# A change to a kernel

A Trainium2 kernel in raw Bass. Each change is traced through the code before it is run; then its result is given, and at the end why.

## The inputs

From the reference program:

~~~python
D_MODEL = 2048
BATCH = 1
SEQ = 512
DEPTH = 1
RNN_WIDTH = D_MODEL // 2
RNN_BLOCKS = 16
RNN_BLOCK_DIM = RNN_WIDTH // RNN_BLOCKS
CONV_WIDTH = 4
LRU_C = 8.0
N_HEADS = 8
HEAD_DIM = 128
ATTN_WIDTH = N_HEADS * HEAD_DIM
IDX_HEADS = 16
IDX_DIM = 64
INDEX_TOPK_MAX = 256
Q_BLOCK = 64
D_FF = 4 * D_MODEL
NORM_EPS = 1e-6
SPLITS = (RNN_WIDTH, RNN_WIDTH, ATTN_WIDTH, ATTN_WIDTH, ATTN_WIDTH,
          IDX_HEADS * IDX_DIM, IDX_DIM, IDX_HEADS, D_MODEL, D_MODEL)
D_IN = sum(SPLITS)
SPLIT_OFFSETS = tuple(int(o) for o in np.cumsum(SPLITS)[:-1])
kernel_name = 'hybrid_rglru_dsa_gated_block'
_drawn_inputs = setup_inputs
def setup_inputs(seed: int = 0) -> dict:
    key = jax.random.key(seed)
    ks = jax.random.split(key, 20)
    f32 = jnp.float32
    def nrm(k, shape, fan_in):
        return jax.random.normal(k, shape, f32) * (fan_in ** -0.5)
    x = jax.random.normal(ks[0], (BATCH, SEQ, D_MODEL), f32)
    norm_mix_g = 1.0 + 0.02 * jax.random.normal(ks[1], (DEPTH, D_MODEL), f32)
    w_in = nrm(ks[2], (DEPTH, D_MODEL, D_IN), D_MODEL)
    conv_w = nrm(ks[3], (DEPTH, CONV_WIDTH, RNN_WIDTH), CONV_WIDTH)
    conv_b = 0.02 * jax.random.normal(ks[4], (DEPTH, RNN_WIDTH), f32)
    w_rg_r = nrm(ks[5], (DEPTH, RNN_BLOCKS, RNN_BLOCK_DIM, RNN_BLOCK_DIM), RNN_BLOCK_DIM)
    b_rg_r = 0.02 * jax.random.normal(ks[6], (DEPTH, RNN_WIDTH), f32)
    w_rg_i = nrm(ks[7], (DEPTH, RNN_BLOCKS, RNN_BLOCK_DIM, RNN_BLOCK_DIM), RNN_BLOCK_DIM)
    b_rg_i = 0.02 * jax.random.normal(ks[8], (DEPTH, RNN_WIDTH), f32)
    u = jax.random.uniform(ks[9], (DEPTH, RNN_WIDTH), f32, 0.9, 0.999)
    a0 = u ** (1.0 / LRU_C)
    lru_lambda = jnp.log(a0) - jnp.log1p(-a0)
    w_branch_rnn = nrm(ks[10], (DEPTH, RNN_WIDTH, D_MODEL), RNN_WIDTH)
    w_branch_attn = nrm(ks[11], (DEPTH, ATTN_WIDTH, D_MODEL), ATTN_WIDTH)
    w_out = nrm(ks[12], (DEPTH, D_MODEL, D_MODEL), D_MODEL)
    norm_mlp_g = 1.0 + 0.02 * jax.random.normal(ks[13], (DEPTH, D_MODEL), f32)
    w_mlp_up = nrm(ks[14], (DEPTH, D_MODEL, D_FF), D_MODEL)
    w_mlp_down = nrm(ks[15], (DEPTH, D_FF, D_MODEL), D_FF)
    norm_final_g = 1.0 + 0.02 * jax.random.normal(ks[16], (D_MODEL,), f32)
    return {'x': x, 'norm_mix_g': norm_mix_g, 'w_in': w_in, 'conv_w': conv_w,
            'conv_b': conv_b, 'w_rg_r': w_rg_r, 'b_rg_r': b_rg_r, 'w_rg_i': w_rg_i,
            'b_rg_i': b_rg_i, 'lru_lambda': lru_lambda, 'w_branch_rnn': w_branch_rnn,
            'w_branch_attn': w_branch_attn, 'w_out': w_out, 'norm_mlp_g': norm_mlp_g,
            'w_mlp_up': w_mlp_up, 'w_mlp_down': w_mlp_down, 'norm_final_g': norm_final_g}
def setup_inputs(seed=0):
    import zlib
    import numpy as np
    out = dict(_drawn_inputs(seed))
    spreads = {}
    factors = {'b_rg_r': 48.384, 'b_rg_i': 36.994, 'norm_mlp_g': 3.154, 'norm_final_g': 8.465}
    for name, (base, spread) in spreads.items():
        noise = np.random.default_rng([zlib.crc32(name.encode()), seed]).standard_normal(out[name].shape)
        drawn = base * np.exp(spread * noise) if base else spread * noise
        out[name] = __import__('jax').numpy.asarray(drawn.astype(out[name].dtype))
    for name, factor in factors.items():
        out[name] = (out[name] * factor).astype(out[name].dtype)
    return out
~~~

## The kernel

This version passes the check below. Parts that the changes do not touch are left out, as marked.

~~~python
import numpy as np
import concourse.bass as bass
from concourse import mybir
F32 = mybir.dt.float32
F32R = mybir.dt.float32r
ACT = mybir.ActivationFunctionType
ALU = mybir.AluOpType
AX = mybir.AxisListType
P = 128
S = 512
D = 2048
RNN = D // 2
HEADS = 8
HD = 128
# ... lines 15 to 20 left out
TT = S // P
KD = D // P
# ... lines 23 to 30 left out
IKW = IDX_DIM + IDX_HEADS
# ... lines 32 to 41 left out
KP = KD // 2
# ... lines 43 to 58 left out
HALVES = [slice(0, IDX_DIM), slice(IDX_DIM, 2 * IDX_DIM)]
CHUNK_W = [P * (t + 1) for t in range(TT)]
CHUNK_O = [sum(CHUNK_W[:t]) for t in range(TT)]
PACKED = sum(CHUNK_W)
# ... lines 63 to 70 left out
class Semaphores:
    def __init__(self, nc):
# ... lines 73 to 123 left out
        self.lru_v = nc.alloc_semaphore("lru_v")
        self.lru_a = nc.alloc_semaphore("lru_a")
        self.scores_ready = nc.alloc_semaphore("scores_ready")
        self.biased = nc.alloc_semaphore("biased")
        self.negmax = nc.alloc_semaphore("negmax")
        self.exped = nc.alloc_semaphore("exped")
# ... lines 130 to 135 stand in the diff
        self.yb_hi = nc.alloc_semaphore("yb_hi")
        self.yb_lo = nc.alloc_semaphore("yb_lo")
        self.mix_ok = nc.alloc_semaphore("mix_ok")
        self.mix_hi = nc.alloc_semaphore("mix_hi")
        self.mix_lo = nc.alloc_semaphore("mix_lo")
        self.h_sp = nc.alloc_semaphore("h_sp")
# ... lines 142 to 183 left out
def hybrid_block(nc, x, g_mix, w_in, conv_w, conv_b, w_r, b_r, w_i, b_i, lam, w_br, w_ba, w_out,
# ... lines 185 to 187 left out
    def at(name, kb, shape, dt):
        return nc.alloc_sbuf_tensor_at(name, shape, dt, offset=BASE + int(kb * KB))
# ... lines 190 to 196 left out
    R3, R4 = 112, 144
# ... lines 198 to 201 left out
    score = at("score", R3 + 20, [P, PACKED - P], F32)
    work = at("work", R3 + 24.5, [P, PACKED - P], F32)
    dist = at("dist", R3 + 29, [P, S], F32)
    mix = at("mix", R3, [P, KD, S], F32)
    junk1 = at("junk1", R4, [P, D], F32)
    diag = at("diag", R4 + 16.125, [P, TT, P], F32)
    ones = at("ones", R4 + 18.125, [P, P], F32)
    rbuf = at("rbuf", R4 + 33, [P, 4, S], F32)
    ikw = at("ikw", R4 + 41, [P, S], F32)
    ikd = at("ikd", R4 + 43, [P, S], F32)
    rx = at("rx", R4, [P, KR, RXW], F32)
    yahi = at("yahi", R4, [P, KR, RXW], F32R)
    rg = at("rg", R4 + 16.125, [P, KR, S], F32)
    yalo = at("yalo", R4 + 16.125, [P, KR, S], F32R)
    lru = {n: at(f"lru_{n}", R4 + 32.125 + 4 * k, [P, 2, S], F32)
           for k, n in enumerate(["xc", "rr", "ii", "aa", "th"])}
    xclo = at("xclo", R4 + 48.125, [P, 2, S], F32R)
    bdhi = at("bdhi", R3 + 28, [P, 2, 2, P], F32R)
    bdlo = at("bdlo", R3 + 30, [P, 2, 2, P], F32R)
    yb = at("yb", R4, [P, KR, S], F32)
    khi = at("khi", R4 + 16, [P, 2, S], F32R)
    klo = at("klo", R4 + 20, [P, 2, S], F32R)
    qhi = at("qhi", R4 + 24, [P, 2, S], F32R)
# ... lines 225 to 232 stand in the diff
    h = at("h", R4, [P, TT, D], F32)
    sqjunk = at("sqjunk", 140, [P, S], F32)
    ga_tmp = at("ga_tmp", R4 + 56, [P, 2, S], F32)
    HALF = S // 2
    hs = [at(f"hs{k}", 190 + 7 * k, [P, 7, HALF], F32) for k in range(2)]
    sum_at = {0: 112, 1: 126, 2: 176, 3: 48, 4: 80, 7: 32}
# ... lines 239 to 276 left out
    par_rows = at("par_rows", R4 + 54.5, [PR_ROWS, P], F32)
    bd = at("bd", R4 + 52.5, [P, 2, 2, P], F32)
# ... lines 279 to 282 left out
    abias = at("abias", top - 5.0, [P, PACKED], F32)
# ... lines 284 to 293 left out
    stream = [nc.alloc_psum_tensor(f"stream{b}", [P, S], F32) for b in range(4)]
    aux = [nc.alloc_psum_tensor(f"aux{b}", [P, S], F32) for b in range(4)]
    bank = stream + aux
    turned = bank[1:7]
# ... lines 298 to 323 left out
    def up_bank(u, j):
        return bank[4 * (u % 2) + "ABC".index(AT[j])]
    def halves(b):
        return b[:].rearrange("p (c n) -> p c n", c=2)
    def dn_buf(g, n):
        return 0 if isinstance(g, int) and g == 0 else 1 - n
    def dn_landed(g, n):
        if isinstance(g, int) and g == 0:
# ... lines 332 to 338 left out
    def dn_bank(n, j, r):
        return bank[4 * n + r] if AT[j] == "A" else bank[(2 if AT[j] == "B" else 3) + 4 * r]
# ... lines 341 to 345 left out
    def _(sp):
        def load(n, slot, dst, src):
            if not isinstance(n, int) or n >= 2:
                sp.wait_ge(s.lo_ready, n - 1)
            sp.dma_start(dst, src).then_inc(raw_in[slot], 16)
        def blocks(n, cols, src, k0=0, units=4, j0=0):
            for j in range(j0, units):
                load(n + j, (U_IQRX + j) % 2, four(raw[(U_IQRX + j) % 2]),
                     src[:, k0 + 4 * j:k0 + 4 * j + 4, cols])
# ... lines 355 to 362 left out
        blocks(U_IQRX, bass.ds(C_IQ, 512), w_in_k, units=1)
# ... lines 364 to 385 left out
        def up_load(i, u, first):
# ... lines 387 to 389 left out
            elif u == 0:
                sp.wait_ge(s.lo_ready, U_ML - 1)
                sp.dma_start(up_b[k][:], w_up_k[:, 1, :, bass.ds(256 * i, 256)]).then_inc(s.up_b[k], 16)
                sp.wait_ge(s.lo_ready, U_ML)
                sp.dma_start(up_a[k][:], w_up_k[:, 0, :, bass.ds(256 * i, 256)]).then_inc(s.up_a[k], 16)
# ... lines 395 to 399 left out
            sp.dma_start(up_a[k][:], w_up_k[:, 0, :, bass.ds(256 * i, 256)]).then_inc(s.up_a[k], 16)
            sp.dma_start(up_b[k][:], w_up_k[:, 1, :, bass.ds(256 * i, 256)]).then_inc(s.up_b[k], 16)
# ... lines 402 to 417 left out
        def dn_load(dst, sem, st, half, c):
            sp.dma_start(dst[:], w_down_k[:, half, bass.ds(4 * (st[0]), 4), dn_cols(st[1], c)]).then_inc(sem, 16)
# ... lines 420 to 427 left out
        def load_sums(g, q):
            sp.dma_start(dsum[q][:].bitcast(F32).rearrange("p c i n -> p (c i n)"),
                         sums_d[bass.ds(g, 1), q].rearrange("a p c i n -> (a p) (c i n)")).then_inc(s.dn_s[q], 16)
# ... lines 431 to 451 left out
        def dn_loads(g, n, more, first=False):
# ... lines 453 to 477 left out
        def dn_group(g, more, first=False):
# ... lines 479 to 494 left out
    def _(pool):
# ... lines 496 to 551 left out
        def hid_sums(i, a21):
            pool.wait_ge(s.up_sq, 2 * i + 4)
            pool.tensor_tensor(hraw[:, S1], a21[:], hraw[:, A22], ALU.subtract).then_inc(s.hs_add, 1)
            pool.tensor_tensor(hraw[:, S3], hraw[:, A11], a21[:], ALU.subtract).then_inc(s.hs_add, 1)
            pool.wait_ge(s.hs_add, 4 * i + 1)
            pool.tensor_tensor(hraw[:, S2], hraw[:, S1], hraw[:, A11], ALU.subtract).then_inc(s.hs_add, 1)
# ... lines 558 to 608 left out
    def _(act):
        act.dma_start(par_rows[PR_GMIX:PR_GMIX + 16, :],
                      g_mix[0].rearrange("(c p) -> c p", p=P)).then_inc(s.gmix_in, 16)
        for row, src, n in ((PR_GMLP, g_mlp[0], 16), (PR_CB, conv_b[0], 8),
                            (PR_BR, b_r[0], 8), (PR_BI, b_i[0], 8), (PR_LAM, lam[0], 8)):
            act.dma_start(par_rows[row:row + n, :], src.rearrange("(c p) -> c p", p=P)).then_inc(s.par_in, 16)
        act.dma_start(par_rows[PR_CW:PR_CW + 32, :],
                      conv_w[0].rearrange("j (c p) -> (j c) p", p=P)).then_inc(s.par_in, 16)
        def hi(n, slot, landed, width=2048):
# ... lines 618 to 620 left out
            nc.scalar.copy(whi[slot][:, 0:width], raw[slot][:, 0:width]).then_inc(s.hi_ready, 1)
# ... lines 622 to 627 left out
        nc.scalar.copy(par[:, 0:KD], bank[0][:, 0:KD]).then_inc(s.par_ok, 1)
        act.wait_ge(s.par_ok, 1)
        for c in range(KD):
            if c == 1:
                act.wait_ge(s.ikw_in, 16)
                nc.scalar.copy(whi[0][:, 0:KP * IKW], raw[0][:, 0:KP * IKW]).then_inc(s.ikw_hi, 1)
            if c == 8:
                act.wait_ge(raw_in[0], 16)
                nc.scalar.copy(whi[0][:, KP * IKW:KD * IKW], raw[0][:, KP * IKW:KD * IKW]).then_inc(s.hi_ready, 1)
                act.wait_ge(s.par_t, 2)
                nc.scalar.copy(par[:, KD:PR_ROWS], bank[0][:, KD:PR_ROWS]).then_inc(s.par_ok, 1)
# ... lines 639 to 653 left out
        def keys():
            act.wait_ge(s.rsb_t, 1)
            nc.scalar.copy(rs_b[:], aux[1][:]).then_inc(s.rsb_ok, 1)
            act.wait_ge(s.drained, 1)
            act.dma_start(ikd[IDX_DIM:2 * IDX_DIM, :], ikw[0:IDX_DIM, :]).then_inc(s.ikd_in, 16)
            nc.scalar.copy(ikhi[0:IDX_DIM, :], ikw[0:IDX_DIM, :]).then_inc(s.ik_hi, 1)
        def keys_again():
# ... lines 661 to 663 left out
            nc.scalar.copy(ikhi[IDX_DIM:P, :], ikd[IDX_DIM:P, :]).then_inc(s.ik_hi, 1)
# ... lines 665 to 680 left out
        for i in range(2):
            for j in range(8):
# ... lines 683 to 686 left out
                for q in range(4):
                    if j == 3:
                        act.wait_ge(s.quarter, 4 * (U_IQRX + 3) + q + 1 + 32 * i)
                        for e in range(2):
                            nc.scalar.copy(iq[HALVES[e], q, e, P:S], stream[q][HALVES[e], P:S]).then_inc(s.iq_hi, 1)
# ... lines 692 to 697 left out
        for i in range(2):
# ... lines 699 to 702 left out
            for q in range(4):
                act.wait_ge(s.quarter, 4 * (U_RG + 3) + q + 1 + 16 * i)
                nc.scalar.copy(rg[:, 4 * i + q], stream[q][:]).then_inc(s.drained, 1)
# ... lines 706 to 712 left out
        for i in range(4):
# ... lines 714 to 718 left out
            nc.scalar.copy(bdhi[:], bd[:]).then_inc(s.lru_hi, 1)
            for j in range(2):
                act.wait_ge(s.lru_v, lru_dve(i, "conv3", j))
                nc.scalar.copy(yahi[:, 2 * i + j, 0:S], lru["xc"][:, j]).then_inc(s.lru_hi, 1)
            for j in range(2):
                act.wait_ge(s.lru_mm, 2 * i + j + 1)
                nc.scalar.activation(lru["rr"][:, j], aux[2 * j][:], ACT.Sigmoid, bias=par[:, bass.ds(PR_BR + 2 * i + j, 1)]).then_inc(s.lru_a, 1)
            for j in range(2):
                nc.scalar.activation(lru["ii"][:, j], aux[2 * j + 1][:], ACT.Sigmoid, bias=par[:, bass.ds(PR_BI + 2 * i + j, 1)]).then_inc(s.lru_a, 1)
            for j in range(2):
                act.wait_ge(s.lru_a, lru_act(i, "r", j))
                nc.scalar.activation(lru["aa"][:, j], lru["rr"][:, j], ACT.Exp, scale=nsp8[:, bass.ds(2 * i + j, 1)]).then_inc(s.lru_a, 1)
            for j in range(2):
                nc.scalar.activation(lru["th"][:, j], lru["rr"][:, j], ACT.Tanh, scale=sp8[:, bass.ds(2 * i + j, 1)]).then_inc(s.lru_a, 1)
# ... lines 733 to 736 left out
            for j in range(2):
                act.wait_ge(s.lru_v, lru_dve(i, "y", j))
                nc.scalar.copy(yahi[:, bass.ds(2 * i + j, 1), 0:S].rearrange("p a n -> p (a n)"), lru["xc"][:, j]).then_inc(s.lru_a, 1)
            next_hi(U_GA, 4, i, 3)
            for q in range(4):
                act.wait_ge(s.quarter, 4 * (U_GA + 3) + q + 1 + 16 * i)
                nc.scalar.copy(mix[:, 4 * i + q], stream[q][:]).then_inc(s.drained, 1)
# ... lines 744 to 748 left out
        def exp_of(H, j):
            act.wait_ge(s.negmax, 4 * H + 4)
            for t in range(TT):
                o = CHUNK_O[t]
                v = sm[:, j, o:o + CHUNK_W[t]]
                nc.scalar.activation(v, v, ACT.Exp, bias=smneg[:, 4 * j + t:4 * j + t + 1],
                                     accum_out=smsum[:, 4 * j + t:4 * j + t + 1]).then_inc(s.exped, 1)
        def pt_copy(H, banks=(2, 3, 4)):
# ... lines 757 to 762 stand in the diff
            nc.scalar.copy(dst, bank[5 + j][:]).then_inc(s.yb_done, 1)
        def head_hi(p, j, dst, scale):
# ... lines 765 to 771 stand in the diff
                exp_of(2 * (p - 1), 0)
                exp_of(2 * (p - 1) + 1, 1)
# ... lines 774 to 783 stand in the diff
                yb_copy(p - 1, 1)
        for i in range(2):
# ... lines 786 to 802 stand in the diff
                yb_copy(3, 1)
                act.wait_ge(s.yb_done, HEADS)
                for c in range(KR):
                    nc.scalar.copy(ybhi[:, c], yb[:, c]).then_inc(s.yb_hi, 1)
            next_hi(U_GB, 6, i, 3)
            for q in range(4):
                act.wait_ge(s.drained, B_GB + q + 1 + 8 * i)
                nc.scalar.activation(gb[:, q], gb[:, q], ACT.Sigmoid).then_inc(s.gb_sig, 1)
            next_hi(U_GB, 6, i, 4)
            if last:
                for c in range(KD - 4):
                    act.wait_ge(s.mix_ok, c + 1)
                    nc.scalar.copy(mhi[:, c], mix[:, c]).then_inc(s.mix_hi, 1)
            next_hi(U_GB, 6, i, 5)
        gate_b(0, True, False)
        with act.Fori(1, 3) as i:
            gate_b(i, False, False)
        gate_b(3, False, True)
        for c in range(KD - 4, KD):
            act.wait_ge(s.mix_ok, c + 1)
            nc.scalar.copy(mhi[:, c], mix[:, c]).then_inc(s.mix_hi, 1)
        def sum_raw(k):
# ... lines 825 to 828 left out
            for q, src, c in ((A11, x1[:, 0:HALF], 0), (A22, x2[:, HALF:S], 1), (A12, x2[:, 0:HALF], 1)):
                nc.scalar.activation(hs[k % 2][:, q], src, ACT.Copy,
                                     scale=par[:, PR_GMLP + 2 * k + c:PR_GMLP + 2 * k + c + 1]).then_inc(s.st_raw, 1)
        def sum_hi(k):
            act.wait_ge(s.st_add, 4 * k + 4)
            nc.scalar.copy(shi[k], hs[k % 2][:]).then_inc(s.st_hi, 1)
        def sum_hi_parts(k, parts, adds):
            act.wait_ge(s.st_add, adds)
            nc.scalar.copy(shi[k][:, parts], hs[k % 2][:, parts]).then_inc(s.st_hi, 1)
        def squares(c, tiles=(0, 1, 2, 3), done=0):
            for e, t in enumerate(tiles):
# ... lines 840 to 846 left out
        for i in range(4):
            for j in range(4):
# ... lines 849 to 852 left out
                if i == 3 and j == 2:
                    act.wait_ge(s.quarter, 4 * U_ML - 4)
                    act.wait_ge(s.up_a[0], 16)
                    nc.scalar.copy(uwhi[0][:], up_parts(0)[4][0]).then_inc(s.up_hi, 1)
# ... lines 857 to 865 left out
        def up_act(g, u, first):
# ... lines 867 to 871 left out
            for j in range(4 if first else 0, 7):
                act.wait_ge(s.up_mm, n + j + 1)
                if j == 1 and not first:
                    act.wait_ge(s.up_c, 3 * i)
                    nc.scalar.copy(snap["U3"][:], a_old).then_inc(s.up_snap, 1)
                if j == 3 and not first:
                    nc.scalar.activation(c21[:], a_old, ACT.Relu).then_inc(s.up_snap, 1)
                if j == 4 and not first:
                    act.wait_ge(s.up_c, 3 * i + 1)
                    nc.scalar.copy(snap["P1"][:], a).then_inc(s.up_snap, 1)
                if j == 5:
                    act.wait_ge(s.up_c, 3 * i + 3)
                    nc.scalar.copy(state_q[:], c).then_inc(s.up_snap, 1)
                if j == 6:
                    act.wait_ge(s.up_c, 3 * i + 2)
                    nc.scalar.copy(snap["U2"][:], a).then_inc(s.up_snap, 1)
# ... lines 888 to 893 left out
                nc.scalar.copy(uwhi[(7 * u + j) % 4][:], parts[j]).then_inc(s.up_hi, 1)
# ... lines 895 to 901 left out
        def hid_relu(g, u):
            i = 4 * g + u - 1
            begun = not isinstance(i, int) or i >= 1
# ... lines 905 to 909 left out
            a21 = h21_last if isinstance(i, int) and i == PAIRS - 1 else h21
            nc.scalar.activation(a21[:], c21[:], ACT.Square).then_inc(s.up_sq, 1)
        def hid_square(g, u):
            i = 4 * g + u - 1
            begun = not isinstance(i, int) or i >= 1
# ... lines 915 to 918 left out
        def hid_hi(g, u):
            i = 4 * g + u - 1
            act.wait_ge(s.hs_add, 4 * i + 4)
            if not isinstance(i, int) or i >= 1:
                act.wait_ge(s.hs_sph[u % 2], 32 * g + 16 * ((u - 2) // 2 + 1))
            nc.scalar.copy(hhi[:], hraw[:]).then_inc(s.hs_hi, 1)
        def first_part(j):
            nc.scalar.copy(uwhi[j][:], up_parts(0)[4][j]).then_inc(s.up_hi, 1)
# ... lines 927 to 941 left out
        nc.scalar.copy(snap["P1"][:], up_bank(0, 0)[:, 0:HALF]).then_inc(s.up_snap, 1)
# ... lines 943 to 965 left out
        def dn_act(g, n, first, last, begins=False):
            st = 2 * g + n
            for m in range(14):
# ... lines 969 to 973 left out
                if first and m == 1:
                    act.wait_ge(s.up_c, 3 * PAIRS)
                    nc.scalar.copy(snap["U3"][:], up_bank(3, 0)[:, 0:HALF]).then_inc(s.up_snap, 1)
# ... lines 977 to 1001 left out
                nc.scalar.copy(dhi[m % 7][:], parts[j]).then_inc(s.dn_hi, 1)
# ... lines 1003 to 1055 left out
    def _(dve):
        V = nc.vector
        def lo(n, slot, width=2048):
            dve.wait_ge(s.hi_ready, n + 1)
            V.tensor_tensor(wlo[slot][:, 0:width], raw[slot][:, 0:width], whi[slot][:, 0:width].bitcast(F32),
                            ALU.subtract).then_inc(s.lo_ready, 1)
# ... lines 1062 to 1065 left out
        for c in range(KD):
            if c == 1:
                dve.wait_ge(s.ikw_hi, 1)
                V.tensor_tensor(wlo[0][:, 0:KP * IKW], raw[0][:, 0:KP * IKW], whi[0][:, 0:KP * IKW].bitcast(F32),
                                ALU.subtract).then_inc(s.ikw_lo, 1)
            if c == 8:
                dve.wait_ge(s.hi_ready, 1)
                V.tensor_tensor(wlo[0][:, KP * IKW:KD * IKW], raw[0][:, KP * IKW:KD * IKW],
                                whi[0][:, KP * IKW:KD * IKW].bitcast(F32), ALU.subtract).then_inc(s.lo_ready, 1)
# ... lines 1075 to 1077 left out
            V.scalar_tensor_tensor(out=ulo[:, c], in0=turned[c % 6][:], scalar=par[:, PR_GMIX + c:PR_GMIX + c + 1],
                                   in1=uhi[:, c].bitcast(F32), op0=ALU.mult, op1=ALU.subtract).then_inc(s.feat_lo, 1)
# ... lines 1080 to 1090 left out
        def lam_op(ins):
            n_lam[0] += 1
            ins.then_inc(s.lam_step, 1)
# ... lines 1094 to 1117 left out
        def keys_lo():
            for k, src in enumerate((ikw, ikd)):
                half = slice(IDX_DIM * k, IDX_DIM * k + IDX_DIM)
                dve.wait_ge(s.ik_hi, k + 1)
                V.tensor_tensor(iklo[half, :], src[half, :], ikhi[half, :].bitcast(F32),
                                ALU.subtract).then_inc(s.ik_lo, 1)
# ... lines 1124 to 1136 left out
        for i in range(2):
            for j in range(8):
# ... lines 1139 to 1144 left out
                if j == 3:
                    for q in range(4):
                        for e in range(2):
                            dve.wait_ge(s.iq_hi, 8 * i + 2 * q + e + 1)
                            ins = V.tensor_tensor(iq[HALVES[1 - e], q, e, P:S], stream[q][HALVES[e], P:S],
                                                  iq[HALVES[e], q, e, P:S].bitcast(F32), ALU.subtract)
                        ins.then_inc(s.drained, 1)
# ... lines 1152 to 1158 left out
        def tk(ins):
            step[0] += 1
            ins.then_inc(s.topk_step, 1)
# ... lines 1162 to 1183 left out
        def one(t, i, j, a=0, b=S):
            return t[:, bass.ds(2 * i + j, 1), a:b].rearrange("p a n -> p (a n)")
        with dve.Fori(0, 4) as i:
            next_lo(U_GA, 4, i, 0)
            for j in range(2):
                V.tensor_scalar(xc[:, j], one(rx, i, j, PAD - 3, RXW - 3), par[:, bass.ds(PR_CW + 2 * i + j, 1)],
                                par[:, bass.ds(PR_CB + 2 * i + j, 1)], ALU.mult, ALU.add).then_inc(s.lru_v, 1)
            for k in range(1, 4):
                for j in range(2):
                    dve.wait_ge(s.lru_v, lru_dve(i, f"conv{k - 1}", j))
                    V.scalar_tensor_tensor(out=xc[:, j], in0=one(rx, i, j, PAD - 3 + k, RXW - 3 + k),
                                           scalar=par[:, bass.ds(PR_CW + 8 * k + 2 * i + j, 1)], in1=xc[:, j],
# ... lines 1196 to 1198 left out
            V.tensor_tensor(bdlo[:], bd[:], bdhi[:].bitcast(F32), ALU.subtract).then_inc(s.lru_lo, 1)
            for j in range(2):
                dve.wait_ge(s.lru_hi, 3 * i + j + 2)
                V.tensor_tensor(xclo[:, j], xc[:, j], one(yahi, i, j).bitcast(F32), ALU.subtract).then_inc(s.lru_lo, 1)
# ... lines 1203 to 1222 left out
            for j in range(2):
                dve.wait_ge(s.lru_a, lru_act(i, "hi", j))
                V.tensor_tensor(one(yalo, i, j), xc[:, j], one(yahi, i, j).bitcast(F32), ALU.subtract).then_inc(s.lru_v, 1)
            dve.wait_ge(s.lru_v, lru_dve(i, "lo", 1))
            next_lo(U_GA, 4, i, 3)
        with dve.Fori(0, 4) as i:
# ... lines 1229 to 1231 left out
            for q in range(4):
                m = mix[:, bass.ds(4 * i + q, 1)].rearrange("p a n -> p (a n)")
# ... lines 1234 to 1236 left out
        def soft(H, j):
            dve.wait_ge(s.scores_ready, H + 1)
            for t in range(TT):
                b, c = place[t]
                o, n = CHUNK_O[t], CHUNK_W[t]
                V.scalar_tensor_tensor(out=sm[:, j, o:o + n], in0=abias[:, o:o + n],
                                       scalar=slopes[:, bass.ds(H, 1)], in1=bank[b + 3 * j][:, c:c + n],
                                       op0=ALU.mult, op1=ALU.add).then_inc(s.biased, 1)
            for t in range(TT):
                o, n = CHUNK_O[t], CHUNK_W[t]
                dve.wait_ge(s.biased, 4 * H + t + 1)
                V.tensor_reduce(smneg[:, 4 * j + t:4 * j + t + 1], sm[:, j, o:o + n], AX.X, ALU.max,
                                negate=True).then_inc(s.negmax, 1)
        def quotient(H, j):
            dve.wait_ge(s.exped, 4 * H + 4)
            V.reciprocal(sminv[:, 4 * j:4 * j + 4], smsum[:, 4 * j:4 * j + 4]).then_inc(s.recip, 1)
            dve.wait_ge(s.recip, H + 1)
# ... lines 1254 to 1257 left out
        def kq_parts(p, j, first, hi_t, lo_t, scale, again=True):
            for m in range(2):
                dve.wait_ge(s.quarter, 4 * (U_KQ + j) + 2 * m + 2 + 16 * p)
                if again:
                    dve.wait_ge(s.kq_lo, 4 * p + first + m - 1)
                V.tensor_tensor(vf[:, m], stream[m][:], rs_b[:], ALU.mult).then_inc(s.drained, 1)
            for m in range(2):
                dve.wait_ge(s.kq_hi, first + m + 1 + 4 * p)
# ... lines 1266 to 1271 stand in the diff
            if lag:
                soft(2 * (p - 1), 0)
                soft(2 * (p - 1) + 1, 1)
                quotient(2 * (p - 1), 0)
            kq_parts(p, 1, 0, khi, klo, 1.0, lag)
# ... lines 1277 to 1283 stand in the diff
                next_lo(U_HD, 4, i, j)
            for t in range(TT):
                dve.wait_ge(s.quarter, 4 * (U_HD + 3 + 4 * i) + t + 1)
                V.tensor_scalar(vv[:, 4 * i:4 * i + 4, t], stream[t][:].rearrange("p (e d) -> p e d", e=4),
                                rs1[:, t:t + 1], None, ALU.mult).then_inc(s.drained, 1)
        heads(0, False)
        with dve.Fori(1, 4) as p:
            heads(p, True)
        def gate_b(i, first, last):
            if first:
                soft(6, 0)
                soft(7, 1)
            for j in range(3):
                next_lo(U_GB, 6, i, j)
# ... lines 1298 to 1303 stand in the diff
                    dve.wait_ge(s.yb_hi, c + 1)
                    V.tensor_tensor(yblo[:, c], yb[:, c], ybhi[:, c].bitcast(F32), ALU.subtract).then_inc(s.yb_lo, 1)
            next_lo(U_GB, 6, i, 3)
            dve.wait_ge(s.drained, B_GB + 8 * i)
            for q in range(4):
                dve.wait_ge(s.quarter, 4 * (U_GB + 3) + q + 1 + 24 * i)
                V.tensor_tensor(gb[:, q], stream[q][:], rs_b[:], ALU.mult).then_inc(s.drained, 1)
            next_lo(U_GB, 6, i, 4)
            if last:
                for c in range(KD - 4):
                    dve.wait_ge(s.mix_hi, c + 1)
                    V.tensor_tensor(mlo[:, c], mix[:, c], mhi[:, c].bitcast(F32), ALU.subtract).then_inc(s.mix_lo, 1)
            next_lo(U_GB, 6, i, 5)
            for q in range(4):
                m = mix[:, 4 * i + q] if isinstance(i, int) else \
                    mix[:, bass.ds(4 * i + q, 1)].rearrange("p a n -> p (a n)")
# ... lines 1320 to 1327 left out
        with dve.Fori(1, 3) as i:
            gate_b(i, False, False)
        gate_b(3, False, True)
        for c in range(KD - 4, KD):
            dve.wait_ge(s.mix_hi, c + 1)
            V.tensor_tensor(mlo[:, c], mix[:, c], mhi[:, c].bitcast(F32), ALU.subtract).then_inc(s.mix_lo, 1)
        def sum_adds(k):
# ... lines 1335 to 1338 left out
            V.scalar_tensor_tensor(out=v[:, S1], in0=x1[:, HALF:S], scalar=g, in1=v[:, A22], op0=ALU.mult,
                                   op1=ALU.subtract).then_inc(s.st_add, 1)
            V.scalar_tensor_tensor(out=v[:, S3], in0=x1[:, HALF:S], scalar=g, in1=v[:, A11], op0=ALU.mult,
                                   op1=ALU.subtract, reverse1=True).then_inc(s.st_add, 1)
            dve.wait_ge(s.st_add, 4 * k + 1)
            V.tensor_tensor(v[:, S2], v[:, S1], v[:, A11], ALU.subtract).then_inc(s.st_add, 1)
            dve.wait_ge(s.st_add, 4 * k + 3)
            V.tensor_tensor(v[:, S4], v[:, S2], v[:, A12], ALU.add).then_inc(s.st_add, 1)
        def sum_lo(k):
            dve.wait_ge(s.st_hi, k + 1)
            V.tensor_tensor(slo[k], hs[k % 2][:], shi[k].bitcast(F32), ALU.subtract).then_inc(s.st_lo, 1)
        def first_add(dst, x, y):
            V.tensor_tensor(dst, x, y, ALU.add).then_inc(s.up_add, 1)
        def first_lo(j):
            dve.wait_ge(s.up_hi, j + 1)
            V.tensor_tensor(uwlo[j][:], up_parts(0)[4][j], uwhi[j][:].bitcast(F32), ALU.subtract).then_inc(s.up_lo, 1)
# ... lines 1355 to 1389 left out
        def up_dve(g, u, first):
# ... lines 1391 to 1398 left out
            for j in range(3 if first else 0, 7):
                if j in (0, 2) and not first:
                    hid_out(i - 1, u - 1, j)
                if j == 0:
                    dve.wait_ge(s.up_a[u % 2], loaded)
                    if not isinstance(n, int) or n:
# ... lines 1405 to 1417 left out
                V.tensor_tensor(uwlo[k][:], parts[j], uwhi[k][:].bitcast(F32), ALU.subtract).then_inc(s.up_lo, 1)
                if j == 0 and (not isinstance(i, int) or i >= 2):
                    hid_lo(i - 2)
        def hid_out(i, u, j):
            dve.wait_ge(s.up_mm, 7 * i + 8 + j)
            dve.wait_ge(s.up_snap, 5 * i + {0: 1, 2: 4}[j])
            if j == 0:
                dve.wait_ge(s.up_sq, 2 * i + 2)
                if isinstance(i, int) and i == 0:
                    dve.wait_ge(s.ss2_ok, 16)
            parts = [(up_bank(u, 3), 0, snap["P1"], ALU.add)] if j == 0 else \
                [(up_bank(u, 5), 1, snap["U2"], ALU.subtract), (None, 2, snap["U3"], ALU.subtract)]
# ... lines 1430 to 1436 left out
        def hid_lo(i):
            dve.wait_ge(s.hs_hi, i + 1)
            V.tensor_tensor(hlo[:], hraw[:], hhi[:].bitcast(F32), ALU.subtract).then_inc(s.hs_lo, 1)
        def last_add(k, dst, raws, adds=None):
# ... lines 1441 to 1446 left out
            if dst == S1:
                ins = V.scalar_tensor_tensor(out=v[:, S1], in0=x1[:, HALF:S], scalar=g, in1=v[:, A22],
                                             op0=ALU.mult, op1=ALU.subtract)
            elif dst == S3:
                ins = V.scalar_tensor_tensor(out=v[:, S3], in0=x1[:, HALF:S], scalar=g, in1=v[:, A11],
                                             op0=ALU.mult, op1=ALU.subtract, reverse1=True)
            elif dst == S2:
                ins = V.tensor_tensor(v[:, S2], v[:, S1], v[:, A11], ALU.subtract)
            else:
                ins = V.tensor_tensor(v[:, S4], v[:, S2], v[:, A12], ALU.add)
            ins.then_inc(s.st_add, 1)
        def last_lo(k, parts, count):
            dve.wait_ge(s.st_hi, count)
            V.tensor_tensor(slo[k][:, parts], hs[k % 2][:, parts], shi[k][:, parts].bitcast(F32),
                            ALU.subtract).then_inc(s.st_lo, 1)
# ... lines 1462 to 1499 left out
        def dn_dve(g, n, first, begins=False):
            st = 2 * g + n
            for m in range(14):
# ... lines 1503 to 1569 left out
                V.tensor_tensor(dlo[m % 7][:], parts[j], dhi[m % 7][:].bitcast(F32), ALU.subtract).then_inc(s.dn_lo, 1)
# ... lines 1571 to 1622 left out
    def _(pe):
        T = nc.tensor
# ... lines 1625 to 1627 left out
        def products(dst, pairs, first, last):
            n = len(pairs)
            for k, (ah, al, bh, bl) in enumerate(pairs):
                T.matmul(dst, ah, bh, start=first and k == 0, stop=False)
                T.matmul(dst, ah, bl, start=False, stop=False)
                ins = T.matmul(dst, al, bh, start=False, stop=last and k == n - 1)
            return ins
        def all_four(d):
            return [d - 4 + m + 1 for m in range(4)]
        def feature_unit(n, slot, hi_t, lo_t, k0, first, last, free, t0=0):
# ... lines 1638 to 1655 left out
        def feature_block(base, i, per, off, units, hi_t, lo_t, free, after=(), t0=0):
# ... lines 1657 to 1662 left out
        def turn_last():
            pe.wait_ge(s.st_raw, 3 * 6)
            pe.wait_ge(s.st_add, 4 * 6 - 2)
            for t in range(TT):
                pe.wait_ge(s.drained, B_WO + 4 * 3 + t + 1)
                for k in (6, 7):
                    for c in range(2):
                        ins = T.transpose(aux[2 * (k % 2) + c][:, P * t:P * t + P],
                                          h[:, t, P * (2 * k + c):P * (2 * k + c) + P], ident[:])
                    if t == TT - 1:
                        ins.then_inc(s.st_t, 1)
        def turn_h(k):
# ... lines 1675 to 1678 left out
            for c in range(2):
                for t in range(TT):
                    ins = T.transpose(aux[2 * (k % 2) + c][:, P * t:P * t + P],
                                      h[:, t, P * (2 * k + c):P * (2 * k + c) + P], ident[:])
            ins.then_inc(s.st_t, 1)
# ... lines 1684 to 1688 left out
        def turn_x(c):
# ... lines 1690 to 1692 left out
            for t in range(TT):
                ins = T.transpose(turned[c % 6][:, P * t:P * t + P], xt[:, t, P * c:P * c + P], ident[:])
            ins.then_inc(s.feat_t, 1)
        for _ in range(12):
            T.transpose(bank[7][:, 0:P], ident[:], ident[:])
        pe.wait_ge(s.gmix_in, 16)
        T.transpose(bank[0][:, 0:KD], par_rows[0:KD, :], ident[0:KD, 0:KD]).then_inc(s.par_t, 1)
        for _ in range(10):
            T.transpose(bank[7][:, 0:P], ident[:], ident[:])
        def index_key(c):
# ... lines 1703 to 1707 left out
            ins = products(aux[3][0:IKW, :], [(wh[:, c], wl[:, c], u_hi[c], u_lo[c])], c == 0, c == KD - 1)
            if c % 4 == 3:
                ins.then_inc(s.quarter, 1)
        for c in range(4):
            turn_x(c)
        for keys, tiles in (((0, 1), (4, 5)), ((2,), (6, 7)), ((3, 4), (8, 9)), ((5, 6), (10, 11)),
# ... lines 1714 to 1718 left out
            if tiles == (6, 7):
                pe.wait_ge(s.par_in, 16 * 6)
                pe.wait_ge(s.par_ok, 1)
                T.transpose(bank[0][:, 0:PR_ROWS], par_rows[:], ident[0:PR_ROWS, 0:PR_ROWS]).then_inc(s.par_t, 1)
        def spread_rs():
            pe.wait_ge(s.zeros_ok, 4)
            pe.wait_ge(s.diag_ok, TT)
            for t in range(TT):
                ins = T.matmul(aux[1][:, P * t:P * t + P], ones[:], diag[:, t], start=True, stop=True)
            ins.then_inc(s.rsb_t, 1)
        def turn_iw():
            pe.wait_ge(s.drained, 1)
            for t in range(1, TT):
                ins = T.transpose(aux[0][:, IKW * (t - 1):IKW * t], ikw[0:IKW, P * t:P * t + P], ident[0:IKW, 0:IKW])
            ins.then_inc(s.iwt, 1)
        def idx_step(i, st):
            j, t = st // 3, 1 + st % 3
            for hh in range(2):
# ... lines 1737 to 1739 left out
                T.matmul(aux[b][:, 0:n], iq[:, j, hh, c], ikhi[:, 0:n], start=True, stop=False)
                T.matmul(aux[b][:, 0:n], iq[:, j, hh, c], iklo[:, 0:n], start=False, stop=True).then_inc(s.idx_mm, 1)
# ... lines 1742 to 1756 left out
        with loop(0, 4) as i:
            def lru_gates():
                for j in range(2):
                    pe.wait_ge(s.lru_lo, 3 * i + j + 2)
                    xh, xl = yahi[:, bass.ds(2 * i + j, 1), 0:S].rearrange("p a n -> p (a n)"), xclo[:, j]
                    for gate in range(2):
                        bh, bl = bdhi[:, j, gate], bdlo[:, j, gate]
                        ins = products(aux[2 * j + gate][:], [(bh, bl, xh, xl)], True, True)
                    ins.then_inc(s.lru_mm, 1)
# ... lines 1766 to 1770 left out
        def pair_unit(n, slot, half, free):
            pe.wait_ge(s.lo_ready, n + 1)
            wh, wl = eight(whi[slot]), eight(wlo[slot])
            for m in range(2):
# ... lines 1775 to 1777 left out
                for k0 in (0, 4):
                    products(stream[m][:], [(wh[:, k, c], wl[:, k, c], u_hi[8 * half + k], u_lo[8 * half + k])
# ... lines 1780 to 1782 left out
        def head_scores(p, first=False):
            for j in range(2):
# ... lines 1785 to 1787 left out
                for t in (3, 2, 0, 1):
                    b, c = place[t]
                    n = CHUNK_W[t]
                    qs = slice(P * t, P * t + P)
                    ins = products(bank[b + 3 * j][:, c:c + n],
                                   [(qhi[:, j, qs], qlo[:, j, qs], khi[:, j, 0:n], klo[:, j, 0:n])], True, True)
                ins.then_inc(s.scores_ready, 1)
# ... lines 1795 to 1801 stand in the diff
                    pe.wait_ge(s.yb_done, HEADS - 1)
                for t in range(kc, TT):
                    o = CHUNK_O[t] + P * kc
# ... lines 1805 to 1815 stand in the diff
            d = B_KQ + 4 * p
            pair_unit(n, U_KQ % 2, 0, d - 2 if lag else d - 4)
            if lag:
                head_scores(p - 1, first)
            pair_unit(n + 1, (U_KQ + 1) % 2, 1, 0)
            if lag:
                turn_p(2 * (p - 1), 0)
            pair_unit(n + 2, U_KQ % 2, 0, d)
            if lag:
                values(2 * (p - 1), 0)
                turn_p(2 * (p - 1) + 1, 1)
            pair_unit(n + 3, (U_KQ + 1) % 2, 1, 0)
            if lag:
                values(2 * (p - 1) + 1, 1)
# ... lines 1830 to 1832 left out
        heads(0, False)
        heads(1, True, True)
        heads(2, True)
        heads(3, True)
        head_scores(3)
        def gate_b(i, first):
# ... lines 1839 to 1846 left out
            if first:
                for j, after in enumerate((after0, after1, after2, lambda: None)):
# ... lines 1849 to 1872 left out
        def up_pe(i, u, first):
# ... lines 1874 to 1877 left out
            for j, q0, q1 in steps:
# ... lines 1879 to 1889 left out
                for q in range(q0, q1):
                    wh, wl, sh, sl = uwhi[k][:, q], uwlo[k][:, q], shi[q][:, j], slo[q][:, j]
                    if AT[j] != "A":
                        if q:
                            T.matmul(dst, wl, sh, start=False, stop=False, skip_group_check=True)
                        ins = T.matmul(both(q), wh, both_parts(q, j), start=opens and q == 0, stop=q == KP - 1,
                                       skip_group_check=True)
                        if q == 0:
                            T.matmul(dst, wl, sh, start=False, stop=False, skip_group_check=True)
                        continue
                    T.matmul(dst, wh, sh, start=opens and q == 0, stop=False, skip_group_check=not opens)
                    T.matmul(dst, wh, sl, start=False, stop=False, skip_group_check=not opens)
                    ins = T.matmul(dst, wl, sh, start=False, stop=q == KP - 1, skip_group_check=not opens)
                if q1 == KP:
                    ins.then_inc(s.up_mm, 1)
# ... lines 1905 to 1909 left out
        def dn_rows(n, j, r, halves_of):
# ... lines 1911 to 1913 left out
            for hf in halves_of:
                for q in range(2):
# ... lines 1916 to 1918 left out
                    T.matmul(dst, sh, wh, start=opens and i == 0, stop=False, skip_group_check=not opens)
                    T.matmul(dst, sh, wl, start=False, stop=False, skip_group_check=not opens)
                    ins = T.matmul(dst, sl, wh, start=False, stop=i == 3, skip_group_check=not opens)
            return ins
        def dn_pe(g, n, last):
            st = 2 * g + n
            for m in range(10 if last else 14):
# ... lines 1926 to 1937 left out
                for r in range(2):
                    ins = dn_rows(n, j, r, (hf,))
                ins.then_inc(s.dn_mm, 1)
# ... lines 1941 to 1972 left out
~~~

## The check

Each version is built for the chip and then run in the instruction-level simulator with its race detector on. The run must end, and the outputs must be finite and agree with the reference within bounds. A version can fail by a data race, a semaphore race, a deadlock, NaN or inf, wrong values, a read of memory that it has not written, or a refusal by the build. The simulator fills memory that was never written with NaN and refuses most reads of bytes that still belong to an earlier tile.

## Change 1, to the kernel above

~~~diff
--- before.py
+++ after.py
@@ -130,6 +130,9 @@
         self.recip = nc.alloc_semaphore("recip")
         self.normed = nc.alloc_semaphore("normed")
         self.p_t = nc.alloc_semaphore("p_t")
+        self.vt_hi = nc.alloc_semaphore("vt_hi")
+        self.vt_lo = nc.alloc_semaphore("vt_lo")
+        self.pt_lo = nc.alloc_semaphore("pt_lo")
         self.pt_done = nc.alloc_semaphore("pt_done")
         self.av_ready = nc.alloc_semaphore("av_ready")
         self.yb_done = nc.alloc_semaphore("yb_done")
@@ -225,8 +228,11 @@
     qlo = at("qlo", R4 + 28, [P, 2, S], F32R)
     vf = at("vf", R4 + 32, [P, 2, S], F32)
     vv = at("vv", R4, [P, HEADS, TT, HD], F32)
+    vhi = at("vhi", R4 + 36, [P, TT, HD], F32R)
+    vlo = at("vlo", R4 + 38, [P, TT, HD], F32R)
     sm = at("sm", R4 + 40, [P, 2, PACKED], F32)
-    pt = at("pt", R4 + 50, [P, PACKED], F32)
+    pt = at("pt", R4 + 50, [P, PACKED], F32R)
+    ptlo = at("ptlo", R4 + 40, [P, 2, PACKED], F32R)
     ybhi = at("ybhi", R4 + 16, [P, KR, S], F32R)
     yblo = at("yblo", R4 + 32, [P, KR, S], F32R)
     gb = at("gb", R4 + 48, [P, 4, S], F32)
@@ -757,6 +763,11 @@
             for b, (o, n) in enumerate(((0, 512), (512, 512), (1024, 256))):
                 act.wait_ge(s.p_t, H + 1)
                 nc.scalar.copy(pt[:, o:o + n], bank[banks[b]][:, 0:n]).then_inc(s.pt_done, 1)
+        def v_hi(H, first=False):
+            if not first:
+                act.wait_ge(s.av_ready, H)
+            src = vv[:, H] if isinstance(H, int) else vv[:, bass.ds(H, 1)].rearrange("p a t d -> p (a t) d")
+            nc.scalar.copy(vhi[:], src).then_inc(s.vt_hi, 1)
         def yb_copy(p, j):
             act.wait_ge(s.av_ready, 2 * p + j + 1)
             dst = yb[:, 2 * p + j] if isinstance(p, int) else yb[:, bass.ds(2 * p + j, 1)].rearrange("p a n -> p (a n)")
@@ -765,7 +776,7 @@
             for m in range(2):
                 act.wait_ge(s.drained, B_KQ + j + m + 4 * p)
                 nc.scalar.activation(dst[:, m], vf[:, m], ACT.Copy, scale=scale).then_inc(s.kq_hi, 1)
-        def heads(p, lag):
+        def heads(p, lag, first=False):
             next_hi(U_KQ, 4, p, 0)
             next_hi(U_KQ, 4, p, 1)
             if lag:
@@ -774,10 +785,12 @@
             head_hi(p, 1, khi, 1.0)
             next_hi(U_KQ, 4, p, 2)
             if lag:
+                v_hi(2 * (p - 1), first)
                 pt_copy(2 * (p - 1))
             next_hi(U_KQ, 4, p, 3)
             if lag:
                 yb_copy(p - 1, 0)
+                v_hi(2 * (p - 1) + 1)
                 pt_copy(2 * (p - 1) + 1)
             head_hi(p, 3, qhi, HD ** -0.5)
             if lag:
@@ -786,17 +799,20 @@
             for j in range(4):
                 next_hi(U_HD, 4, i, j)
         heads(0, False)
-        with act.Fori(1, 4) as p:
-            heads(p, True)
+        heads(1, True, True)
+        heads(2, True)
+        heads(3, True)
         def gate_b(i, first, last):
             next_hi(U_GB, 6, i, 0)
             if first:
                 exp_of(6, 0)
                 exp_of(7, 1)
+                v_hi(6)
                 pt_copy(6, (4, 7, 6))
             next_hi(U_GB, 6, i, 1)
             if first:
                 yb_copy(3, 0)
+                v_hi(7)
                 pt_copy(7, (4, 7, 5))
             next_hi(U_GB, 6, i, 2)
             if first:
@@ -1266,6 +1282,15 @@
                 V.scalar_tensor_tensor(out=lo_t[:, m], in0=vf[:, m], scalar=scale,
                                        in1=hi_t[:, m].bitcast(F32), op0=ALU.mult,
                                        op1=ALU.subtract).then_inc(s.kq_lo, 1)
+        def v_rest(H):
+            dve.wait_ge(s.vt_hi, H + 1)
+            src = vv[:, H] if isinstance(H, int) else vv[:, bass.ds(H, 1)].rearrange("p a t d -> p (a t) d")
+            V.tensor_tensor(vlo[:], src, vhi[:].bitcast(F32), ALU.subtract).then_inc(s.vt_lo, 1)
+        def pt_rest(H, j, banks=(2, 3, 4)):
+            for b, (o, n) in enumerate(((0, 512), (512, 512), (1024, 256))):
+                dve.wait_ge(s.pt_done, 3 * H + b + 1)
+                V.tensor_tensor(ptlo[:, j, o:o + n], bank[banks[b]][:, 0:n], pt[:, o:o + n].bitcast(F32),
+                                ALU.subtract).then_inc(s.pt_lo, 1)
         def heads(p, lag):
             next_lo(U_KQ, 4, p, 0)
             next_lo(U_KQ, 4, p, 1)
@@ -1277,7 +1302,13 @@
             if lag:
                 quotient(2 * (p - 1) + 1, 1)
             next_lo(U_KQ, 4, p, 2)
+            if lag:
+                v_rest(2 * (p - 1))
+                pt_rest(2 * (p - 1), 0)
             next_lo(U_KQ, 4, p, 3)
+            if lag:
+                v_rest(2 * (p - 1) + 1)
+                pt_rest(2 * (p - 1) + 1, 1)
             kq_parts(p, 3, 2, qhi, qlo, HD ** -0.5)
         for i in range(2):
             for j in range(4):
@@ -1298,6 +1329,11 @@
                 if first and j == 0:
                     quotient(6, 0)
                     quotient(7, 1)
+                    v_rest(6)
+                    pt_rest(6, 0, (4, 7, 6))
+                if first and j == 1:
+                    v_rest(7)
+                    pt_rest(7, 1, (4, 7, 5))
             if first:
                 dve.wait_ge(s.av_ready, HEADS)
                 for c in range(KR):
@@ -1795,7 +1831,7 @@
         def turn_p(H, j, banks=(2, 3, 4)):
             pe.wait_ge(s.normed, 4 * H + 4)
             if j == 1:
-                pe.wait_ge(s.pt_done, 3 * H)
+                pe.wait_ge(s.pt_lo, 3 * H)
             for kc in (0, 1, 3, 2):
                 b, c = [(banks[0], 0), (banks[1], 0), (banks[2], 0), (banks[1], 384)][kc]
                 if kc == 2 and banks[2] == 5:
@@ -1805,11 +1841,13 @@
                     ins = T.transpose(bank[b][:, c + P * (t - kc):c + P * (t - kc) + P], sm[:, j, o:o + P], ident[:])
             ins.then_inc(s.p_t, 1)
         def values(H, j):
-            pe.wait_ge(s.pt_done, 3 * H + 3)
+            pe.wait_ge(s.vt_lo, H + 1)
+            pe.wait_ge(s.pt_lo, 3 * H + 3)
             for kc in range(TT):
                 o = [0, 512, 1024, 896][kc]
                 n = S - P * kc
-                ins = T.matmul(bank[5 + j][:, P * kc:S], vv[:, H, kc], pt[:, o:o + n], start=kc == 0, stop=kc == 3)
+                ins = products(bank[5 + j][:, P * kc:S], [(vhi[:, kc], vlo[:, kc], pt[:, o:o + n], ptlo[:, j, o:o + n])],
+                               kc == 0, kc == 3)
             ins.then_inc(s.av_ready, 1)
         def heads(p, lag, first=False):
             n = U_KQ + 4 * p
~~~

### Trace

1. Hunks in order.
 - Three new semaphores: `vt_hi`, `vt_lo`, `pt_lo`.
 - `vhi` at R4+36 and `vlo` at R4+38 (2 KiB each per partition). `pt` becomes F32R. `ptlo` sits at R4+40, the address of `sm`.
 - ACT: `v_hi(H)` copies `vv[:, H]` to `vhi`, with a wait on `av_ready`. It is called before each `pt_copy`, and `heads` is unrolled for p = 1..3.
 - DVE: `v_rest` writes `vlo`. `pt_rest` writes `ptlo[:, j]` from the transpose banks minus `pt`. Both are called in `heads` and `gate_b`.
 - PE: `turn_p` and `values` wait on `pt_lo`/`vt_lo`, and `values` becomes three F32R products.

2. Layout. PACKED = 128+256+384+512 = 1280 columns, 5 KiB. `sm` and `ptlo` both occupy R4+40..50, with index j on the same 5 KiB, and `pt` is R4+50..55. `vf` ends at R4+36, so `vhi` 36..38 and `vlo` 38..40 fill the hole below `sm`. Printed names over that hole are `rbuf` and `lru` (earlier phases) and `yblo` (R4+32..48, later). The allocations in lines 239 to 276 and 279 to 282 are left out, so a small tensor in that hole cannot be excluded from print.

3. Does `ptlo[:, j]` destroy `sm[:, j]` before the transposes have read it? `pt_rest(H, j)` starts with `dve.wait_ge(s.pt_done, 3 * H + b + 1)`. ACT raises `pt_done` only after `act.wait_ge(s.p_t, H + 1)`, and `p_t` is on the last transpose of head H. The Trainium skill's TensorE page says matmuls complete in program order, and a transpose is one, so all ten transposes are over. The other half, `sm[:, 1 - j]`, is not touched. Closed.

4. Does the next `soft` overwrite `ptlo[:, j]` while `values` still reads it? For p=2, `soft(2, 0)` waits `scores_ready` ≥ 3, raised by `head_scores(1)`. In the PE queue that follows `values(1, 1)` of heads(1), so both `values(0,0)` and `values(1,1)` are complete. `soft(3, 1)` waits ≥ 4. For heads 6 and 7, `scores_ready` ≥ 7 and 8 come from `head_scores(3)`, after `values(5, 1)`. Closed.

5. Reuse of `vhi`, `vlo` and `pt`.
 - `v_hi(0, True)` needs no wait for a reader. `v_hi(1)` waits `av_ready` ≥ 1, `v_hi(2)` ≥ 2, `v_hi(7)` ≥ 7, so each previous reader on PE is done.
 - `v_rest(H)` waits `vt_hi` ≥ H+1, which follows that ACT wait; hence `vlo` is free too.
 - `pt_copy(H)` waits `p_t` ≥ H+1. `turn_p(H)` for j=1 waited `pt_lo` ≥ 3H. For j=0, `values(H-1)` earlier in the queue waited `pt_lo` ≥ 3(H-1)+3 = 3H. So neither DVE nor PE still reads the old `pt`.

6. `yb` lies on `vv`: both at R4, 2 KiB per head. Does `yb_copy` erase a `vv[:, H]` still wanted? It waits `av_ready` ≥ H+1. `values(H)` waited `vt_lo` ≥ H+1, after DVE read `vv[:, H]`, and ACT's own read preceded `vt_hi`. Heads above H lie in other bytes. The first read of `vv` is ordered after its DVE writes: `head_hi(p, 1, ...)` has ACT wait `drained` past B_KQ before `v_hi`, and DVE waits on `vt_hi` in turn. Closed.

7. PSUM. `pt_rest` part b reads its bank after ACT finished copying that part, while ACT may be on part b+1, a different bank: (2,3,4), (4,7,6), (4,7,5) are all distinct.
 - PE next writes banks 2 to 4 in `turn_p(1, 1)`, behind `pt_lo` ≥ 3, or in `head_scores`, after `values(1,1)` waited ≥ 6. Pair units use `stream[0]` and `stream[1]`.
 - For head 7, banks 4 and 7 wait `pt_lo` ≥ 21. Bank 5 has the printed wait `pe.wait_ge(s.yb_done, HEADS - 1)`. `values(7, 1)` writes bank 6 after `turn_p(7)`'s wait of 21 has covered the read of bank 6.
 - The parts cover 0..512, 512..1024 and 1024..1280, and the bank with kc=1 is filled 0..384 and 384..512 by kc=3. No unwritten column is read.

8. Deadlock for p=1. DVE: `next_lo` 0 and 1, soft 0 and 1, `quotient(0)`, `kq_parts(1)`, `quotient(1)`, `next_lo` 2, `v_rest(0)`, `pt_rest(0)`, `next_lo` 3, `v_rest(1)`, `pt_rest(1)`, `kq_parts(3)`. PE: unit n, scores, unit n+1, `turn_p(0)`, unit n+2, `values(0)`, `turn_p(1)`, unit n+3, `values(1)`.
 - `pt_rest(0)` needs `turn_p(0)`, which needs only `normed` 4 from `quotient(0)`.
 - `v_rest(1)` needs `v_hi(1)`, which needs `values(0)`, which needs `pt_lo` 3 and `vt_lo` 1, both earlier on DVE. `pt_rest(1)` needs `turn_p(1)`, which follows `values(0)`.
 - Unit n+3 needs at most `next_lo` 3, ahead of `v_rest(1)`. `kq_parts(3)` then finds its quarters. With two slots, `next_lo` 3 waits for no unit past n+2, and that unit and its predecessors need nothing behind `next_lo` 3 on DVE.
 The cycle does not close.

9. gate_b(0). The `after0..2` bodies (lines 1839 to 1846) are left out. ACT already had to finish `pt_copy(6)` before `next_hi(..., 1)` and `pt_copy(7)` before `next_hi(..., 2)`. PE therefore performs `turn_p(6)` without the unit converted by `next_hi(1)`, and `turn_p(7)` without that of `next_hi(2)`. DVE places `pt_rest(6)` before `next_lo(1)` and `pt_rest(7)` before `next_lo(2)`, at the matching points. `quotient(6)` and `quotient(7)` come first, so `normed` is supplied. `v_rest(7)` needs `v_hi(7)`, after `values(6)`, whose terms are all earlier on DVE. No cycle on what is printed.

10. The tail. `yblo` covers `vhi`, `vlo` and most of `ptlo`; `gb` covers the rest and `pt`. DVE writes them after `dve.wait_ge(s.av_ready, HEADS)`, so PE has read everything. ACT's write of `vhi` precedes that by `vt_hi`. Closed.

11. Operands and arithmetic. `ptlo` subtracts one PSUM tensor and one SBUF tensor; the PSUM page allows one PSUM tensor input. All tiles start at partition 0. `vhi[:, kc]` is 128×128 stationary, and the moving widths are 512, 384, 256 and 128, within one bank. All four operands are F32R written as F32R by ACT or DVE. `products` starts on the first matmul for kc=0 over all 512 columns and stops at kc=3. The dropped low-times-low term is tiny. The symbolic `vv[:, bass.ds(H, 1)]` rearranges to [P, 4, 128], as `vhi` has. In unrolled ACT heads, p is an int, which `yb_copy` handles.

12. Semaphores. `vt_hi` is raised by ACT alone, `vt_lo` and `pt_lo` by DVE alone, each in queue order, with counts 1 per head and 3 per head. No wait can be met by a different increment.

13. Weighing: no printed line yields a fault. The riskiest access is `ptlo` written over `sm`, closed by `pt_done` behind `p_t` on one side and by `scores_ready` behind `values` on the other. The residue is the unseen allocations in R4+36..40 and the unseen `after` hooks. The forecast is that the version passes.

Verdict before the run: it passes the check (chance of passing: 88 in 100).

### Result

The version passed the check.

## Why change 1 passed

A near version read memory that it had not written, or went out of bounds:

~~~text
RuntimeError: Attempt to read data for sbuf tensor abias_177 (id: 134) accessed memory that's potentially conflicting with
  - ptlo_96 (line 192, 
~~~

From that version to this one:

~~~diff
--- before.py
+++ after.py
@@ -233,5 +233,5 @@
     sm = at("sm", R4 + 40, [P, 2, PACKED], F32)
     pt = at("pt", R4 + 50, [P, PACKED], F32R)
-    ptlo = at("ptlo", R4 + 55, [P, PACKED], F32R)
+    ptlo = at("ptlo", R4 + 40, [P, 2, PACKED], F32R)
     ybhi = at("ybhi", R4 + 16, [P, KR, S], F32R)
     yblo = at("yblo", R4 + 32, [P, KR, S], F32R)
@@ -801,6 +801,6 @@
         heads(0, False)
         heads(1, True, True)
-        with act.Fori(2, 4) as p:
-            heads(p, True)
+        heads(2, True)
+        heads(3, True)
         def gate_b(i, first, last):
             next_hi(U_GB, 6, i, 0)
@@ -1287,8 +1287,8 @@
             src = vv[:, H] if isinstance(H, int) else vv[:, bass.ds(H, 1)].rearrange("p a t d -> p (a t) d")
             V.tensor_tensor(vlo[:], src, vhi[:].bitcast(F32), ALU.subtract).then_inc(s.vt_lo, 1)
-        def pt_rest(H, banks=(2, 3, 4)):
+        def pt_rest(H, j, banks=(2, 3, 4)):
             for b, (o, n) in enumerate(((0, 512), (512, 512), (1024, 256))):
                 dve.wait_ge(s.pt_done, 3 * H + b + 1)
-                V.tensor_tensor(ptlo[:, o:o + n], bank[banks[b]][:, 0:n], pt[:, o:o + n].bitcast(F32),
+                V.tensor_tensor(ptlo[:, j, o:o + n], bank[banks[b]][:, 0:n], pt[:, o:o + n].bitcast(F32),
                                 ALU.subtract).then_inc(s.pt_lo, 1)
         def heads(p, lag):
@@ -1305,9 +1305,9 @@
             if lag:
                 v_rest(2 * (p - 1))
-                pt_rest(2 * (p - 1))
+                pt_rest(2 * (p - 1), 0)
             next_lo(U_KQ, 4, p, 3)
             if lag:
                 v_rest(2 * (p - 1) + 1)
-                pt_rest(2 * (p - 1) + 1)
+                pt_rest(2 * (p - 1) + 1, 1)
             kq_parts(p, 3, 2, qhi, qlo, HD ** -0.5)
         for i in range(2):
@@ -1331,8 +1331,8 @@
                     quotient(7, 1)
                     v_rest(6)
-                    pt_rest(6, (4, 7, 6))
+                    pt_rest(6, 0, (4, 7, 6))
                 if first and j == 1:
                     v_rest(7)
-                    pt_rest(7, (4, 7, 5))
+                    pt_rest(7, 1, (4, 7, 5))
             if first:
                 dve.wait_ge(s.av_ready, HEADS)
@@ -1847,5 +1847,5 @@
                 o = [0, 512, 1024, 896][kc]
                 n = S - P * kc
-                ins = products(bank[5 + j][:, P * kc:S], [(vhi[:, kc], vlo[:, kc], pt[:, o:o + n], ptlo[:, o:o + n])],
+                ins = products(bank[5 + j][:, P * kc:S], [(vhi[:, kc], vlo[:, kc], pt[:, o:o + n], ptlo[:, j, o:o + n])],
                                kc == 0, kc == 3)
             ins.then_inc(s.av_ready, 1)
~~~

The riskiest access is `ptlo` written over `sm`, at the same address `R4 + 40`, with the same shape and the same index j. It holds because `pt_rest` writes `ptlo[:, j, o:o + n]` only after `dve.wait_ge(s.pt_done, 3 * H + b + 1)`. ACT raises `pt_done` behind `act.wait_ge(s.p_t, H + 1)`, and `p_t` rides on the last transpose that reads `sm[:, j]`. In the other direction, `soft` waits `scores_ready`, which PE raises after the earlier `values` that read `ptlo`.

The near version put `ptlo` at `R4 + 55`, as `[P, PACKED]`. With R4 = 144 and 5 KiB, that is 199 to 204. The message says that a read of `abias` met memory potentially conflicting with `ptlo`. `abias` is `[P, PACKED]` at `top - 5.0`, another 5 KiB, and `soft` reads it for every head. The value of `top` is not printed, so the fact that the two overlap comes from the message, whose printed part gives no byte range. Moving `ptlo` onto `sm` ends it at 194, away from those bytes, and costs no space, because `sm[:, j]` is dead once transposed. The rule comes from the code and the message: two tensors may share bytes only when the last read of each value precedes the other tensor's next write over it, and `abias` stays live through head 7.

The trace in hindsight. The forecast was right. Step 3 decided it, with step 4 for the reverse order: `p_t`, then `pt_done`, protects `sm`; `scores_ready` protects `ptlo`. Recounted: `sm` and `ptlo` span R4+40 to R4+50, `pt` R4+50 to R4+55, `vhi` and `vlo` R4+36 to R4+40.

Step 10's "`gb` covers the rest and `pt`" holds: `gb` is 8 KiB at R4+48, ending at R4+56, and its first write comes after the `av_ready` wait in DVE order.

Steps 2 and 9 rested on left-out allocations and `after` bodies. The pass settles both doubts for the simulator; the chip is not run.

To carry over. When a new buffer is laid over a live one at a fixed address, find the last read of the old bytes and the wait that puts it before the first new write, then do the same for the next reuse. A tensor read in every trip and not rewritten in between, as `abias` is in the printed lines, leaves no such gap until its last read.
